# A change to a kernel

A Trainium2 kernel in raw Bass. Each change is traced through the code before it is run; then its result is given, and at the end why.

## The inputs

From the reference program:

~~~python
D_MODEL = 1024
BATCH = 1
SEQ = 256
DEPTH = 2
N_MIXERS = 3
Q_BLOCK = 128
ROPE_THETA = 10000.0
EPS = 1e-6
MAX_POS_OFFSET = 1024
SB_HEADS = 16
SB_HEAD_DIM = D_MODEL // SB_HEADS
MLA_HEADS = 16
MLA_Q_RANK = 384
MLA_KV_RANK = 256
MLA_NOPE = 64
MLA_ROPE = 32
MLA_V = 64
DIFF_HEADS = 8
DIFF_HEAD_DIM = D_MODEL // (2 * DIFF_HEADS)
N_GROUPS = 4
EXPERTS_PER_GROUP = 4
N_EXPERTS = N_GROUPS * EXPERTS_PER_GROUP
EXPERT_TOPK = 2
EXPERT_FF = 512
kernel_name = 'hybrid_sb_mla_diff_hmoe_adaln'
_drawn_inputs = setup_inputs
def setup_inputs(seed: int = 0) -> dict:
    key = jax.random.key(seed)
    ks = iter(jax.random.split(key, 40))
    def nrm(shape, scale):
        return jax.random.normal(next(ks), shape, jnp.float32) * scale
    D = D_MODEL
    n_sb = len(range(0, DEPTH, N_MIXERS))
    n_mla = len(range(1, DEPTH, N_MIXERS))
    n_diff = len(range(2, DEPTH, N_MIXERS))
    x = nrm((BATCH, SEQ, D), 1.0)
    c = nrm((BATCH, D), 1.0)
    positions = jnp.arange(SEQ, dtype=jnp.int32)[None, :] + jax.random.randint(
        next(ks), (BATCH, 1), 0, MAX_POS_OFFSET, dtype=jnp.int32)
    gate_offset = jnp.zeros((6 * D,), jnp.float32).at[2 * D:3 * D].set(1.0).at[5 * D:].set(1.0)
    lat_w = MLA_Q_RANK + MLA_KV_RANK + MLA_ROPE
    return {
        'x': x,
        'c': c,
        'positions': positions,
        'norm_mix_g': 1.0 + nrm((DEPTH, D), 0.1),
        'norm_ffn_g': 1.0 + nrm((DEPTH, D), 0.1),
        'ada_w': nrm((DEPTH, D, 6 * D), 0.1 * D ** -0.5),
        'ada_b': nrm((DEPTH, 6 * D), 0.02) + gate_offset,
        'sb_w_qkv': nrm((n_sb, D, 3 * D), D ** -0.5),
        'sb_w_o': nrm((n_sb, D, D), D ** -0.5),
        'mla_w_in': nrm((n_mla, D, lat_w), D ** -0.5),
        'mla_g_q': 1.0 + nrm((n_mla, MLA_Q_RANK), 0.1),
        'mla_g_kv': 1.0 + nrm((n_mla, MLA_KV_RANK), 0.1),
        'mla_w_q_up': nrm((n_mla, MLA_Q_RANK, MLA_HEADS * (MLA_NOPE + MLA_ROPE)), MLA_Q_RANK ** -0.5),
        'mla_w_kv_up': nrm((n_mla, MLA_KV_RANK, MLA_HEADS * (MLA_NOPE + MLA_V)), MLA_KV_RANK ** -0.5),
        'mla_w_o': nrm((n_mla, MLA_HEADS * MLA_V, D), (MLA_HEADS * MLA_V) ** -0.5),
        'diff_w_qkv': nrm((n_diff, D, 3 * D), D ** -0.5),
        'diff_lam_q1': nrm((n_diff, DIFF_HEAD_DIM), 0.1),
        'diff_lam_k1': nrm((n_diff, DIFF_HEAD_DIM), 0.1),
        'diff_lam_q2': nrm((n_diff, DIFF_HEAD_DIM), 0.1),
        'diff_lam_k2': nrm((n_diff, DIFF_HEAD_DIM), 0.1),
        'diff_g_sub': 1.0 + nrm((n_diff, 2 * DIFF_HEAD_DIM), 0.1),
        'diff_w_o': nrm((n_diff, D, D), D ** -0.5),
        'moe_w_group': nrm((DEPTH, D, N_GROUPS), D ** -0.5),
        'moe_b_group': nrm((DEPTH, N_GROUPS), 0.01),
        'moe_w_router': nrm((DEPTH, D, N_EXPERTS), D ** -0.5),
        'moe_b_router': nrm((DEPTH, N_EXPERTS), 0.01),
        'moe_w_gate_up': nrm((DEPTH, N_EXPERTS, D, 2 * EXPERT_FF), D ** -0.5),
        'moe_w_down': nrm((DEPTH, N_EXPERTS, EXPERT_FF, D), EXPERT_FF ** -0.5),
        'final_g': 1.0 + nrm((D,), 0.1),
    }
def setup_inputs(seed=0):
    import zlib
    import numpy as np
    out = dict(_drawn_inputs(seed))
    spreads = {}
    factors = {'moe_b_router': 12.466}
    for name, (base, spread) in spreads.items():
        noise = np.random.default_rng([zlib.crc32(name.encode()), seed]).standard_normal(out[name].shape)
        drawn = base * np.exp(spread * noise) if base else spread * noise
        out[name] = __import__('jax').numpy.asarray(drawn.astype(out[name].dtype))
    for name, factor in factors.items():
        out[name] = (out[name] * factor).astype(out[name].dtype)
    return out
~~~

## The kernel

This version passes the check below. Parts that the changes do not touch are left out, as marked.

~~~python
from contextlib import ExitStack
import concourse.bass as bass
# ... lines 3 to 8 stand in the diff
AX = mybir.AxisListType
P = 128
D = 1024
T = 256
KD = D // P
TT = T // P
HEADS = 16
DH = 64
QR, KVR, ROPE = 384, 256, 32
QK = DH + ROPE
NE, NG, EPG = 16, 4, 4
FF = 512
MOD = 6 * D // P
# ... lines 22 to 27 stand in the diff
TWO0 = 20
TLAT = TWO0 + 8
TUP = TLAT + 6
# ... lines 31 to 34 left out
def build(nc, x, c, positions, norm_mix_g, norm_ffn_g, ada_w, ada_b, sb_w_qkv, sb_w_o,
# ... lines 36 to 46 left out
    def chunk(name, slot, src, k, n):
        uses[slot] += 1
        where[name] = (slot, uses[slot], k, n)
        stream.append((name, slot, src, k, n))
    def cols(w, a, b):
        return w[:, a:b].rearrange("(k p) n -> p k n", p=P)
# ... lines 53 to 57 left out
    for n, (kind, i) in enumerate([("ada0", i) for i in range(4)] + qkv_order + ada_rest):
        if kind in ("q", "k", "v"):
# ... lines 60 to 66 left out
    first = [len(stream), 0]
    base = [list(uses), 0]
# ... lines 69 to 79 stand in the diff
    base[1] = list(uses)
    with ExitStack() as ctx:
        def sb(name, shape, dt=F32):
# ... lines 83 to 95 stand in the diff
        neg_tri = sb("neg_tri", [P, P])
        strict = sb("strict", [P, P])
# ... lines 98 to 101 left out
        prio = sb("prio", [P, 4])
# ... lines 103 to 113 left out
        sc = [[sb(f"sc{i}_{b}", [P, 384]) for b in range(2)] for i in range(5)]
        st = [sb(f"st{b}", [P, 8]) for b in range(2)]
# ... lines 116 to 126 stand in the diff
        raw_rope = [OT[:, 0, :], OT[:, 1, :], OT[:, 2, :], OT[:, 3, :], OT[:, 5, :]]
        ang, turns, sin_part = sc[3][0][:, 0:T], sc[3][1][:, 0:T], OT[:, 6, :]
        hg = [QT[:, 0:4, :], QT[:, 4:8, :]]
        silu = [sc[0][b][:, 0:T] for b in range(2)]
        gate_row = [sc[1][b][:, 0:T] for b in range(2)]
        diag = sc[2][0][:, 0:T].rearrange("p (t n) -> p t n", t=TT)
        GU = [[ring[3 * b + i][:, :].rearrange("p (k n) -> p k n", k=4) for i in range(2)] for b in range(2)]
        q_nope_w = ring[3][:, 0:3 * D].rearrange("p (k n) -> p k n", k=3)
# ... lines 135 to 140 stand in the diff
        pool_chain = sem("pool_chain")
        packed = sem("packed")
# ... lines 143 to 147 left out
        loaded = [sem(f"loaded{s}") for s in range(SLOTS)]
        x_turned = sem("x_turned")
        x_ready = sem("x_ready")
# ... lines 151 to 159 left out
        tile_done = sem("tile_done")
# ... lines 161 to 178 left out
        aT_ready = sem("aT_ready")
        rope_ready = sem("rope_ready")
# ... lines 181 to 194 stand in the diff
        used_up = {}
        for n in range(4):
# ... lines 197 to 199 left out
        for half in range(2):
            used_up[("k", half)] = (tile_done, 10 * half + 4)
            used_up[("q", half)] = (tile_done, 10 * half + 8)
            used_up[("v", half)] = (tile_done, 10 * half + 10)
            used_up[("wo0", half)] = (tile_done, TWO0 + 4 * half + 4)
# ... lines 205 to 210 stand in the diff
            return ring[slot][:, 0:k * n].rearrange("p (k n) -> p k n", k=k)
        def wait_weights(eng, name):
            slot, use, _, _ = where[name]
            eng.wait_ge(loaded[slot], 16 * use)
        def wait_tiles(eng, last):
            for kind in "va":
                count = owner[:last + 1].count(kind)
                if count:
                    eng.wait_ge(tile_kept[kind], count)
        block = ctx.enter_context(nc.Block())
        @block.sync
        def _(sp):
# ... lines 223 to 238 left out
            def experts(layer):
# ... lines 240 to 243 left out
                with sp.Fori(1, NE // 2) as i:
                    for b in range(2):
                        for part in range(3):
                            if part < 2:
                                sp.wait_ge(gu_done, i * 8 + (64 * layer + 4 * b - 4))
                            else:
                                sp.wait_ge(down_done, i * 2 + (17 * layer + b))
                            load_expert_part(layer, b, part, bass.ds(i * 2 + b, 1))
                for b in range(2):
                    before[3 * b] = before[3 * b + 1] = (gu_done, 64 * layer + 4 * (NE - 1 + b))
# ... lines 254 to 259 stand in the diff
            for entry in stream[first[0]:first[1]]:
                load(entry)
            experts(1)
            sp.wait_ge(y_ready, 4)
            sp.dma_start(out[0].rearrange("(t p) d -> p t d", p=P), V[:, :, :]).then_inc(stored, 16)
            sp.wait_ge(stored, 16)
        @block.gpsimd
        def _(pool):
# ... lines 268 to 275 left out
            nc.gpsimd.affine_select(out=ident[:, :], in_=ident[:, :], compare_op=ALU.not_equal, fill=1.0, base=0,
                                    pattern=[[-1, P]], channel_multiplier=1).then_inc(consts, 1)
            nc.gpsimd.memset(ones[:, :], 1.0).then_inc(consts, 1)
            pool.dma_start(pos_i, positions.broadcast_to([P, T])).then_inc(small_loaded, 16)
            pool.dma_start(freq[:, :], inv_freq.rearrange("(p o) -> p o", o=1)).then_inc(small_loaded, 16)
            for l in range(2):
                pool.dma_start(wr[:, l, :, 0:NG], moe_w_group[l].rearrange("(k p) n -> p k n", p=P)).then_inc(small_loaded, 16)
# ... lines 283 to 288 stand in the diff
                nc.gpsimd.memset(prio[:, j:j + 1], float(4 - j))
            nc.gpsimd.memset(neg_tri[:, :], -1.0)
            nc.gpsimd.memset(strict[:, :], 1.0)
            nc.gpsimd.memset(bias_strict[:, :], 0.0)
# ... lines 293 to 298 stand in the diff
                                    pattern=[[1, P]], channel_multiplier=-1)
            for part in (0, 256):
                nc.gpsimd.affine_select(out=bias_strict[:, part:part + P], in_=bias_strict[:, part:part + P],
                                        compare_op=ALU.is_gt, fill=NEG, base=0, pattern=[[1, P]],
                                        channel_multiplier=-1)
# ... lines 304 to 309 left out
            nc.gpsimd.affine_select(out=halves[:, :, 1, :], in_=halves[:, :, 1, :], compare_op=ALU.not_equal,
                                    fill=1.0, base=0, pattern=[[-32, 4], [-1, 16]],
                                    channel_multiplier=1).then_inc(consts, 1)
            for h in range(HEADS):
                pool.wait_ge(sp_ready, h + 1)
                for at in (0, 256):
                    ins = nc.gpsimd.tensor_tensor(sc[2][h % 2][:, at:at + P], sc[2][h % 2][:, at:at + P],
# ... lines 317 to 337 stand in the diff
                    nc.gpsimd.tensor_copy(q_nope_w[:, :, 512 * i:512 * i + 512].rearrange("p k (h d) -> p k h d", d=DH),
                                          w[:, :, :, 0:DH])
# ... lines 340 to 350 stand in the diff
        @block.tensor
        def _(pe):
# ... lines 353 to 449 left out
            def moe(layer):
# ... lines 451 to 454 left out
                for t in range(TT):
                    for k in range(KD):
# ... lines 457 to 478 stand in the diff
                                                   GU[b][k // 4][:, k % 4, u * FF + f * P:u * FF + (f + 1) * P],
                                                   hT[:, k, :], start=(k == 0), stop=(k == KD - 1))
# ... lines 481 to 492 stand in the diff
            pe.wait_ge(h_ready, 24)
            for i in range(2):
                wait_weights(pe, ("win", i))
            win = [weights(("win", i)) for i in range(2)]
            for j in range(5):
                projection(lambda k: win[k // 4][:, k % 4, j * P:(j + 1) * P], lambda k: hT[:, k, :], KD)
            pe.wait_ge(packed, 2)
# ... lines 500 to 505 left out
            pe.wait_ge(packed, 5)
# ... lines 507 to 510 left out
            for g in range(5):
# ... lines 512 to 518 stand in the diff
            for t in range(TT):
# ... lines 520 to 582 left out
        def _(dve):
            v = nc.vector
            links = [0]
            def link(ins):
                links[0] += 1
                ins.then_inc(dve_chain, 1)
                dve.wait_ge(dve_chain, links[0])
# ... lines 590 to 673 left out
            def residual_tiles(first, layer, ready):
                for d in range(KD):
                    j = first + d
                    dve.wait_ge(tile_done, j + 1)
                    v.scalar_tensor_tensor(out=xT[:, d, :], in0=banks[j % 4][:, 0:T],
                                           scalar=mod[:, layer, 16 + d:17 + d], in1=xT[:, d, :],
# ... lines 680 to 753 stand in the diff
                for j in range(lo, hi):
                    if owner[j] == "v":
                        dst, n = latent_place(j)
                        dve.wait_ge(tile_done, j + 1)
# ... lines 758 to 812 left out
        def _(act):
            s = nc.scalar
            links = [0]
            def link(ins):
                links[0] += 1
                ins.then_inc(act_chain, 1)
                act.wait_ge(act_chain, links[0])
# ... lines 820 to 835 left out
            for h in range(HEADS + 2):
                if h < HEADS:
# ... lines 838 to 843 left out
                    s.activation(e, e, ACT.Ln, bias=1.0).then_inc(soft_ready, 1)
                if h >= 2:
# ... lines 846 to 849 left out
                    s.activation(sc[3][g % 2][:, :], sc[4][g % 2][:, :], ACT.Exp).then_inc(a_ready, 1)
            def moe(layer):
# ... lines 852 to 869 stand in the diff
            root(3)
            def keep(lo, hi):
                for j in range(lo, hi):
                    if owner[j] == "a":
                        dst, n = latent_place(j)
                        act.wait_ge(tile_done, j + 1)
                        s.activation(dst, banks[j % 4][:, 0:n], ACT.Copy).then_inc(tile_kept["a"], 1)
# ... lines 877 to 915 left out
    half = _np.arange(0, ROPE, 2, dtype=_np.float32) / _np.float32(ROPE)
    arrays["in_inv_freq"] = _np.tile(_np.float32(THETA) ** (-half), 2 * P // ROPE).astype(_np.float32)
    for name, a in arrays.items():
        args.append(nc.dram_tensor(name, a.shape, _mybir.dt.from_np(a.dtype), kind="ExternalInput").ap())
# ... lines 920 to 923 left out
~~~

## The check

Each version is built for the chip and then run in the instruction-level simulator with its race detector on. The run must end, and the outputs must be finite and agree with the reference within bounds. A version can fail by a data race, a semaphore race, a deadlock, NaN or inf, wrong values, a read of memory that it has not written, or a refusal by the build. The simulator fills memory that was never written with NaN and refuses most reads of bytes that still belong to an earlier tile.

## Change 1, to the kernel above

~~~diff
--- before.py
+++ after.py
@@ -3,6 +3,7 @@
 import numpy as np
 from concourse import mybir
 F32 = mybir.dt.float32
+F32R = mybir.dt.float32r
 I32 = mybir.dt.int32
 ALU = mybir.AluOpType
 ACT = mybir.ActivationFunctionType
@@ -22,6 +23,8 @@
 EPS = 1e-6
 THETA = 10000.0
 NEG = -1.0e30
+CAP = 64
+FEW = CAP
 SLOTS = 8
 SLOT = 4096
 TQKV = 0
@@ -69,11 +72,11 @@
     for s in range(6):
         uses[s] += NE // 2
     for i in range(2):
-        chunk(("win", i), 6 + i, mla_w_in[0][512 * i:512 * i + 512].rearrange("(k p) n -> p k n", p=P), 4,
+        chunk(("win", i), i, mla_w_in[0][512 * i:512 * i + 512].rearrange("(k p) n -> p k n", p=P), 4,
               QR + KVR + ROPE)
+    chunk(("kvup", 0), 2, cols(mla_w_kv_up[0], 0, 2048), KVR // P, 2048)
     for i in range(2):
-        chunk(("qup", i), i, cols(mla_w_q_up[0], 768 * i, 768 * i + 768), QR // P, 768)
-    chunk(("kvup", 0), 2, cols(mla_w_kv_up[0], 0, 2048), KVR // P, 2048)
+        chunk(("qup", i), 6 + i, cols(mla_w_q_up[0], 768 * i, 768 * i + 768), QR // P, 768)
     for i in range(2):
         chunk(("wo1", i), 6 + i, cols(mla_w_o[0], 512 * i, 512 * i + 512), KD, 512)
     first[1] = len(stream)
@@ -83,13 +86,17 @@
             return ctx.enter_context(nc.sbuf_tensor(name, shape, dt))
         def sem(name):
             return ctx.enter_context(nc.semaphore(name))
-        ring = [sb(f"ring{s}", [P, SLOT]) for s in range(SLOTS)]
+        end = nc.sbuf_usable_end // 64 * 64
+        side = [end - 2 * 4 * SLOT, end - 4 * SLOT]
+        def at(name, shape, dt, offset):
+            return nc.alloc_sbuf_tensor_at(name, shape, dt, offset=offset)
+        ring = [sb(f"ring{s}", [P, SLOT]) for s in range(SLOTS - 2)]
+        ring += [at(f"ring{6 + n}", [P, SLOT], F32, side[n]) for n in range(2)]
         xT = sb("xT", [P, KD, T])
         hT = sb("hT", [P, KD, T])
-        QT = sb("QT", [P, 8, T])
-        KT = sb("KT", [P, 8, T])
-        V = sb("V", [P, TT, D])
-        OT = sb("OT", [P, 8, T])
+        big = sb("big", [P, 4 * 8 * T])
+        QT, KT, OT = (big[:, n * 8 * T:(n + 1) * 8 * T].rearrange("p (k t) -> p k t", k=8) for n in (0, 1, 3))
+        V = big[:, 2 * 8 * T:3 * 8 * T].rearrange("p (t n) -> p t n", t=TT)
         ident = sb("ident", [P, P])
         ones = sb("ones", [P, P])
         neg_ones = sb("neg_ones", [P, P])
@@ -116,11 +123,16 @@
         wr = sb("wr", [P, 2, KD, NG + NE])
         br = sb("br", [P, 2, NG + NE])
         lg = sb("lg", [P, TT, NG + NE])
-        rt = sb("rt", [P, 12, 16])
+        mask = sb("mask", [P, TT, NE])
+        slot_no = sb("slot_no", [P, CAP])
+        slot_i = sb("slot_i", [P, CAP], I32)
+        most = sb("most", [P, 1])
+        most_i = sb("most_i", [P, 1], I32)
+        slot_gate = sb("slot_gate", [P, NE // 2])
         gates = sb("gates", [P, TT, NE])
         k_rope = sb("k_rope", [P, T])
         x_nat = V
-        sq = V[:, :, :].rearrange("p t (k n) -> p (t k) n", n=T)
+        sq = V.rearrange("p t (k n) -> p (t k) n", n=T)
         lat = OT
         q_rope = [hT[:, 5, :], hT[:, 6, :], hT[:, 7, :], bias_strict[:, 0:T]]
         pos_i = sc[4][0][:, 0:T].bitcast(I32)
@@ -135,6 +147,13 @@
         q_rope_w = KT[:, 0:6, :].rearrange("p (k a) t -> p k (a t)", k=3)
         k_nope_w = ring[4][:, 0:2 * D].rearrange("p (k n) -> p k n", k=2)
         k_rope_w = ring[4][:, 2 * D:2 * D + KD * P].rearrange("p (k n) -> p k n", k=KD)
+        tok = [at(f"tok{n}", [P, TT, D], F32R, side[0] + n * 4 * TT * D) for n in range(2)]
+        Y = [tok[n][:, 0, :] for n in range(2)]
+        pick = at("pick", [P, TT, NE * CAP], F32R, side[1])
+        pick_T = at("pick_T", [P, NE // 2, T], F32R, side[1] + 4 * TT * NE * CAP)
+        XG = big[:, :].rearrange("p (k s) -> p k s", k=KD)
+        hs = [sc[2][b][:, 0:4 * CAP].rearrange("p (f s) -> p f s", f=4) for b in range(2)]
+        act_s = [sc[0][b][:, 0:CAP] for b in range(2)]
         DN = [ring[3 * b + 2][:, :].rearrange("p (k n) -> p k n", k=4) for b in range(2)]
         banks = [ctx.enter_context(nc.psum_tensor(f"bank{b}", [P, 512], F32)) for b in range(8)]
         consts = sem("consts")
@@ -181,14 +200,39 @@
         logit_done = sem("logit_done")
         route_in = sem("route_in")
         route_out = sem("route_out")
-        diag_ready = sem("diag_ready")
-        gate_done = sem("gate_done")
-        gate_ready = sem("gate_ready")
         gu_done = sem("gu_done")
-        silu_ready = sem("silu_ready")
-        gu_read = sem("gu_read")
-        hg_ready = sem("hg_ready")
         down_done = sem("down_done")
+        hn_turned = sem("hn_turned")
+        hn_high = sem("hn_high")
+        hn_ready = sem("hn_ready")
+        mask_ready = sem("mask_ready")
+        rank_done = sem("rank_done")
+        most_ready = sem("most_ready")
+        gates_ready = sem("gates_ready")
+        acc_done = sem("acc_done")
+        class PerLayer:
+            def __init__(self, layer):
+                def own(name):
+                    return sem(f"{name}_{layer}")
+                self.diag_ready = own("diag_ready")
+                self.gate_done = own("gate_done")
+                self.gate_ready = own("gate_ready")
+                self.silu_ready = own("silu_ready")
+                self.gu_read = own("gu_read")
+                self.hg_ready = own("hg_ready")
+                self.pick_ready = own("pick_ready")
+                self.slot_gate_done = own("slot_gate_done")
+                self.slot_gate_ready = own("slot_gate_ready")
+                self.pick_turned = own("pick_turned")
+                self.pick_T_ready = own("pick_T_ready")
+                self.gathered = own("gathered")
+                self.kept = {"v": own("gather_kept_vector"), "a": own("gather_kept_scalar")}
+                self.act_ready = own("act_ready")
+                self.hs_ready = own("hs_ready")
+                self.y_high = own("y_high")
+                self.y_done = own("y_done")
+                self.scattered = own("scattered")
+        per_layer = [PerLayer(layer) for layer in range(2)]
         y_turned = sem("y_turned")
         y_ready = sem("y_ready")
         stored = sem("stored")
@@ -205,6 +249,7 @@
             used_up[("win", half)] = (tile_done, TUP)
             used_up[("qup", half)] = (packed, 5)
             used_up[("wo1", half)] = (tile_done, TWO1 + 4 * half + 4)
+            used_up[("win", half)] = (tile_done, TUP)
         used_up[("kvup", 0)] = (tile_done, TWO1)
         def weights(name):
             slot, _, k, n = where[name]
@@ -254,6 +299,7 @@
                     before[3 * b + 2] = (down_done, 17 * layer + NE + b)
                 before[3] = (tile_done, TUP + 8)
                 before[4] = (tile_done, TKV + 8)
+                before[6] = before[7] = (x_ready, 5 + layer)
             for entry in stream[:first[0]]:
                 load(entry)
             experts(0)
@@ -283,6 +329,7 @@
                 pool.dma_start(wr[:, l, :, NG:], moe_w_router[l].rearrange("(k p) n -> p k n", p=P)).then_inc(small_loaded, 16)
                 pool.dma_start(br[:, l, 0:NG], moe_b_group[l:l + 1].broadcast_to([P, NG])).then_inc(small_loaded, 16)
                 pool.dma_start(br[:, l, NG:], moe_b_router[l:l + 1].broadcast_to([P, NE])).then_inc(small_loaded, 16)
+            nc.gpsimd.iota(slot_i[:, :], pattern=[[1, CAP]], base=1, channel_multiplier=0)
             nc.gpsimd.memset(zeros[:, :], 0.0)
             nc.gpsimd.memset(neg_ones[:, :], -1.0)
             for j in range(4):
@@ -293,6 +340,7 @@
             nc.gpsimd.memset(bias_causal[:, :], 0.0)
             nc.gpsimd.memset(rot[:, :], 0.0).then_inc(pool_chain, 1)
             pool.wait_ge(pool_chain, 2)
+            nc.gpsimd.tensor_copy(slot_no[:, :], slot_i[:, :])
             nc.gpsimd.affine_select(out=neg_tri[:, :], in_=neg_tri[:, :], compare_op=ALU.is_ge, fill=0.0, base=0,
                                     pattern=[[-1, P]], channel_multiplier=1)
             nc.gpsimd.affine_select(out=strict[:, :], in_=strict[:, :], compare_op=ALU.is_gt, fill=0.0, base=0,
@@ -317,21 +365,28 @@
                                                   strict[:, :], ALU.mult)
                 ins.then_inc(spm_ready, 1)
             def gate_experts(layer):
-                with pool.Fori(0, NE // 2) as i:
-                    for b in range(2):
-                        e0 = NE * layer + b
-                        pool.wait_ge(gate_ready, i * 2 + (e0 + 1))
-                        for f in range(4):
-                            pool.wait_ge(gu_read, i * 8 + (65 * layer + 4 * b + f + 2))
-                            nc.gpsimd.tensor_tensor(hg[b][:, f, :], hg[b][:, f, :], gate_row[b],
-                                                    ALU.mult).then_inc(hg_ready, 1)
+                q = per_layer[layer]
+                pool.wait_ge(most_ready, layer + 1)
+                with pool.If(pool.value_load(most_i[0:1, 0:1], min_val=0, max_val=T) > FEW):
+                    with pool.Fori(0, NE // 2) as i:
+                        for b in range(2):
+                            pool.wait_ge(q.gate_ready, i * 2 + (b + 1))
+                            for f in range(4):
+                                pool.wait_ge(q.gu_read, i * 8 + (4 * b + f + 2))
+                                nc.gpsimd.tensor_tensor(hg[b][:, f, :], hg[b][:, f, :], gate_row[b],
+                                                        ALU.mult).then_inc(q.hg_ready, 1)
             def pack_mixer1():
                 pool.wait_ge(gu_done, 4 * NE)
+                pool.wait_ge(down_done, 1 + NE)
                 for i in range(2):
                     wait_weights(pool, ("win", i))
                     nc.gpsimd.tensor_copy(
                         k_rope_w[:, 4 * i:4 * i + 4, :].rearrange("p k (c r) -> p k c r", c=4),
                         weights(("win", i))[:, :, QR + KVR:].unsqueeze(2).broadcast_to([P, 4, 4, ROPE])).then_inc(packed, 1)
+                wait_weights(pool, ("kvup", 0))
+                nc.gpsimd.tensor_copy(k_nope_w.rearrange("p k (h d) -> p k h d", d=DH),
+                                      weights(("kvup", 0)).rearrange("p k (h d) -> p k h d", d=2 * DH)[:, :, :, 0:DH]) \
+                    .then_inc(packed, 1)
                 for i in range(2):
                     wait_weights(pool, ("qup", i))
                     w = weights(("qup", i)).rearrange("p k (h d) -> p k h d", d=QK)
@@ -340,11 +395,7 @@
                     ins = nc.gpsimd.tensor_copy(
                         q_rope_w[:, :, 256 * i:256 * i + 256].rearrange("p k (h d) -> p k h d", d=ROPE),
                         w[:, :, :, DH:QK])
-                    ins.then_inc(packed, 1 + i)
-                wait_weights(pool, ("kvup", 0))
-                nc.gpsimd.tensor_copy(k_nope_w.rearrange("p k (h d) -> p k h d", d=DH),
-                                      weights(("kvup", 0)).rearrange("p k (h d) -> p k h d", d=2 * DH)[:, :, :, 0:DH]) \
-                    .then_inc(packed, 1)
+                    ins.then_inc(packed, 1)
             gate_experts(0)
             pack_mixer1()
             gate_experts(1)
@@ -457,22 +508,49 @@
                         mm = pe.matmul(banks[7][:, t * 32:t * 32 + NG + NE], hT[:, k, t * P:(t + 1) * P],
                                        wr[:, layer, k, :], start=(k == 0), stop=(k == KD - 1))
                 mm.then_inc(logit_done, 1)
+                for t in range(TT):
+                    for half in range(2):
+                        for k in range(4):
+                            tr = pe.transpose(banks[2 * t + half][:, k * P:(k + 1) * P],
+                                              hT[:, 4 * half + k, t * P:(t + 1) * P], ident[:, :])
+                        tr.then_inc(hn_turned, 1)
+                pe.wait_ge(mask_ready, layer + 1)
+                for t in range(TT):
+                    at = banks[6][:, t * NE:(t + 1) * NE]
+                    if t:
+                        pe.matmul(at, ones[:, :], mask[:, 0, :], start=True, stop=False)
+                    pe.matmul(at, strict[:, :], mask[:, t, :], start=(t == 0), stop=True)
+                pe.matmul(banks[6][:, 32:32 + NE], ones[:, :], mask[:, 0, :], start=True, stop=False)
+                pe.matmul(banks[6][:, 32:32 + NE], ones[:, :], mask[:, 1, :], start=False,
+                          stop=True).then_inc(rank_done, 1)
+                pe.wait_ge(hn_ready, 4 * (layer + 1))
+                pe.wait_ge(most_ready, layer + 1)
+                few = pe.value_load(most_i[0:1, 0:1], min_val=0, max_val=T)
+                with pe.If(few > FEW):
+                    clear_accumulators()
+                    dense_experts(layer)
+                with pe.Else():
+                    sparse_experts(layer)
+                pe.drain().then_inc(acc_done, 1)
+            def clear_accumulators():
                 for b in range(4):
                     mm = pe.matmul(banks[b][:, :], zeros[:, :], zeros[:, :].unsqueeze(1).broadcast_to([P, 4, P]),
                                    start=True, stop=False, skip_group_check=True)
                 mm.then_inc(down_done, 1)
-                pe.wait_ge(gu_read, 65 * layer + 1)
+            def dense_experts(layer):
+                q = per_layer[layer]
+                pe.wait_ge(q.gu_read, 1)
                 with pe.Fori(0, NE // 2) as i:
                     for b in range(2):
-                        pe.wait_ge(diag_ready, i * 2 + (NE * layer + b + 1))
+                        pe.wait_ge(q.diag_ready, i * 2 + (b + 1))
                         for t in range(TT):
                             mm = pe.matmul(banks[6][:, t * P:(t + 1) * P], ones[:, :], diag[:, t, :],
                                            start=True, stop=True)
-                        mm.then_inc(gate_done, 1)
+                        mm.then_inc(q.gate_done, 1)
                         for part in range(2):
                             pe.wait_ge(loaded[3 * b + part], i * 16 + 16 * (base[layer][3 * b + part] + 1))
                         for f in range(4):
-                            pe.wait_ge(gu_read, i * 8 + (65 * layer + 4 * b + f))
+                            pe.wait_ge(q.gu_read, i * 8 + (4 * b + f))
                             for u in range(2):
                                 for k in range(KD):
                                     mm = pe.matmul(banks[4 + f % 2][:, u * T:(u + 1) * T],
@@ -481,12 +559,88 @@
                             mm.then_inc(gu_done, 1)
                         pe.wait_ge(loaded[3 * b + 2], i * 16 + 16 * (base[layer][3 * b + 2] + 1))
                         for f in range(4):
-                            pe.wait_ge(hg_ready, i * 8 + (64 * layer + 4 * b + f + 1))
+                            pe.wait_ge(q.hg_ready, i * 8 + (4 * b + f + 1))
                             for d in range(KD):
                                 mm = pe.matmul(banks[d // 2][:, (d % 2) * T:(d % 2 + 1) * T],
                                                DN[b][:, f, d * P:(d + 1) * P], hg[b][:, f, :],
                                                start=False, stop=False, skip_group_check=True)
                         mm.then_inc(down_done, 1)
+            def gate_up(layer, i, b, first=False):
+                q = per_layer[layer]
+                for part in range(2):
+                    pe.wait_ge(loaded[3 * b + part], i * 16 + 16 * (base[layer][3 * b + part] + 1))
+                tokens = bass.ds(i * (2 * CAP) + b * CAP, CAP)
+                for f in range(4):
+                    if not (first and f < 2):
+                        pe.wait_ge(q.hs_ready, i * 8 + (4 * b + f - 1))
+                    for u in range(2):
+                        for k in range(KD):
+                            mm = pe.matmul(banks[4 + f % 2][:, u * CAP:(u + 1) * CAP],
+                                           GU[b][k // 4][:, k % 4, u * FF + f * P:u * FF + (f + 1) * P],
+                                           XG[:, k, tokens], start=(k == 0), stop=(k == KD - 1))
+                    mm.then_inc(gu_done, 1)
+            def down(layer, i, b):
+                q = per_layer[layer]
+                pe.wait_ge(loaded[3 * b + 2], i * 16 + 16 * (base[layer][3 * b + 2] + 1))
+                pe.wait_ge(q.y_done, i * 2)
+                for f in range(4):
+                    pe.wait_ge(q.hs_ready, i * 8 + (4 * b + f + 1))
+                    for half in range(2):
+                        mm = pe.matmul(banks[6 + half][CAP * b:CAP * (b + 1), :], hs[b][:, f, :],
+                                       DN[b][:, f, 512 * half:512 * half + 512], start=(f == 0), stop=(f == 3))
+                mm.then_inc(down_done, 1)
+            def scatter(layer, i):
+                q = per_layer[layer]
+                pe.wait_ge(q.y_done, i * 2 + 2)
+                for part in range(2):
+                    for d in range(KD):
+                        mm = pe.matmul(banks[d // 2][:, (d % 2) * T:(d % 2 + 1) * T], Y[part][:, d * P:(d + 1) * P],
+                                       pick_T[:, bass.ds(i, 1), :].rearrange("p a t -> p (a t)"),
+                                       start=False, stop=False, skip_group_check=True)
+                mm.then_inc(q.scattered, 1)
+            def sparse_experts(layer):
+                q = per_layer[layer]
+                pe.wait_ge(q.pick_ready, 1)
+                pe.wait_ge(gates_ready, layer + 1)
+                for p in range(NE // 2):
+                    for t in range(TT):
+                        mm = pe.matmul(banks[7][:, 2 * p:2 * p + 2], pick[:, t, p * P:(p + 1) * P].bitcast(F32),
+                                       gates[:, t, 2 * p:2 * p + 2], start=(t == 0), stop=(t == 1))
+                mm.then_inc(q.slot_gate_done, 1)
+                for b in range(4):
+                    for n in range(4):
+                        p, t = 2 * b + n // 2, n % 2
+                        tr = pe.transpose(banks[b][:, n * P:(n + 1) * P], pick[:, t, p * P:(p + 1) * P].bitcast(F32),
+                                          ident[:, :])
+                    tr.then_inc(q.pick_turned, 1)
+                pe.wait_ge(q.slot_gate_ready, 1)
+                for half in range(2):
+                    for d in range(KD):
+                        n = KD * half + d
+                        if n >= 4:
+                            pe.wait_ge(q.kept["va"[n % 2]], (n - 4) // 2 + 1)
+                        for t in range(TT):
+                            for part in range(2):
+                                mm = pe.matmul(banks[4 + n % 4][:, :], tok[part][:, t, d * P:(d + 1) * P],
+                                               pick[:, t, half * 512:half * 512 + 512], start=(t + part == 0),
+                                               stop=(t + part == 2))
+                        mm.then_inc(q.gathered, 1)
+                pe.wait_ge(q.pick_T_ready, 4)
+                clear_accumulators()
+                for kind in "va":
+                    pe.wait_ge(q.kept[kind], KD)
+                gate_up(layer, 0, 0, first=True)
+                with pe.Fori(0, NE // 2 - 1) as i:
+                    down(layer, i, 0)
+                    gate_up(layer, i, 1)
+                    down(layer, i, 1)
+                    gate_up(layer, i + 1, 0)
+                    scatter(layer, i)
+                last = NE // 2 - 1
+                down(layer, last, 0)
+                gate_up(layer, last, 1)
+                down(layer, last, 1)
+                scatter(layer, last)
             moe(0)
             pe.wait_ge(sq_ready, 3)
             sum_squares(range(KD))
@@ -512,7 +666,6 @@
                 wait_tiles(pe, TUP + 8 + g if g < 4 else TUP + 11)
                 projection(lambda k: rot[:, :], lambda k: raw_rope[g], 1)
             wait_weights(pe, ("kvup", 0))
-            pe.wait_ge(packed, 6)
             kvup = weights(("kvup", 0)).rearrange("p k (h d) -> p k h d", d=2 * DH)
             for p in range(8):
                 projection(lambda k: k_nope_w[:, k, p * P:(p + 1) * P], lambda k: hT[:, 3 + k, :], 2)
@@ -680,74 +833,134 @@
                                            op0=ALU.mult, op1=ALU.add).then_inc(tile_kept["v"], 1)
                 dve.wait_ge(tile_kept["v"], nth[first + KD - 1])
             residual_tiles(TWO0, 0, 8)
+            def field(n, *dims):
+                at = sc[3 + n // 12][0][:, (n % 12) * 32:(n % 12) * 32 + 32].rearrange("p (t n) -> p t n", t=TT)
+                return at[:, :, 0:dims[0]] if dims else at[:, :, 0]
+            def spread(a, n):
+                return a.unsqueeze(2).broadcast_to([P, TT, n])
             def first_of(hot, vals, top):
-                eq, best = rt[:, 3, 0:4], rt[:, 4, 0:1]
-                link(v.tensor_scalar(eq, vals, top, None, ALU.is_equal))
-                link(v.tensor_tensor(eq, eq, prio[:, :], ALU.mult))
-                link(v.reduce_max(best, eq, AX.X))
-                link(v.tensor_scalar(hot, eq, best, None, ALU.is_equal))
+                eq, best = field(0, 4), field(1)
+                link(v.tensor_tensor(eq, vals, spread(top, 4), ALU.is_equal))
+                link(v.tensor_tensor(eq, eq, prio[:, :].unsqueeze(1).broadcast_to([P, TT, 4]), ALU.mult))
+                link(v.tensor_reduce(best, eq, AX.X, ALU.max))
+                link(v.tensor_tensor(hot, eq, spread(best, 4), ALU.is_equal))
+            def by_group(a):
+                return a.rearrange("p t (g j) -> p t g j", g=NG)
             def moe(layer):
                 norm((2, 6)[layer], gs[:, 1 + 2 * layer, :], mod[:, layer, 24:32])
                 dve.wait_ge(logit_done, layer + 1)
                 link(v.tensor_tensor(lg[:, :, :],
                                      banks[7][:, 0:64].rearrange("p (t n) -> p t n", t=2)[:, :, 0:NG + NE],
                                      br[:, layer, :].unsqueeze(1).broadcast_to([P, TT, NG + NE]), ALU.add))
+                g, e = lg[:, :, 0:NG], lg[:, :, NG:]
+                gmax, group, picked, ein = field(2), field(3, 4), field(4, 16), field(5, 4)
+                m1, m2, hot1, hot2, rest, both = field(6), field(7), field(8, 4), field(9, 4), field(10, 4), field(11, 4)
+                gdiff, gexp, mdiff, mexp = field(12, 4), field(13, 4), field(14), field(15)
+                gsum, w1, w2 = field(16), field(17), field(18)
+                link(v.tensor_reduce(gmax, g, AX.X, ALU.max))
+                v.tensor_tensor(gdiff, g, spread(gmax, NG), ALU.subtract).then_inc(route_in, 1)
+                first_of(group, g, gmax)
+                link(v.tensor_tensor(by_group(picked), by_group(e),
+                                     group.unsqueeze(3).broadcast_to([P, TT, NG, EPG]), ALU.mult))
+                link(v.tensor_reduce(ein, picked.rearrange("p t (g j) -> p t j g", g=NG), AX.X, ALU.add))
+                link(v.tensor_reduce(m1, ein, AX.X, ALU.max))
+                first_of(hot1, ein, m1)
+                link(v.scalar_tensor_tensor(out=rest, in0=hot1, scalar=NEG, in1=ein, op0=ALU.mult, op1=ALU.add))
+                link(v.tensor_reduce(m2, rest, AX.X, ALU.max))
+                first_of(hot2, rest, m2)
+                v.tensor_tensor(mdiff, m2, m1, ALU.subtract).then_inc(route_in, 1)
+                link(v.tensor_tensor(both, hot1, hot2, ALU.add))
+                v.tensor_tensor(by_group(mask[:, :, :]), both.unsqueeze(2).broadcast_to([P, TT, NG, EPG]),
+                                group.unsqueeze(3).broadcast_to([P, TT, NG, EPG]), ALU.mult).then_inc(mask_ready, 1)
                 for t in range(TT):
-                    g, e = lg[:, t, 0:NG], lg[:, t, NG:]
-                    gmax, gneg, gsum, gw = (rt[:, 0, q:q + 1] for q in range(4))
-                    group = rt[:, 2, 0:4]
-                    link(v.reduce_max(gmax, g, AX.X))
-                    v.tensor_scalar(gneg, gmax, -1.0, None, ALU.mult).then_inc(route_in, 1)
-                    dve.wait_ge(route_out, 4 * layer + 2 * t + 1)
-                    link(v.reciprocal(gw, gsum))
-                    first_of(group, g, gmax)
-                    picked = rt[:, 6, 0:16].rearrange("p (g j) -> p g j", g=NG)
-                    link(v.tensor_tensor(picked, e.rearrange("p (g j) -> p g j", g=NG),
-                                         group.unsqueeze(2).broadcast_to([P, NG, EPG]), ALU.mult))
-                    ein = rt[:, 7, 0:4]
-                    link(v.tensor_reduce(ein, picked.rearrange("p g j -> p j g"), AX.X, ALU.add))
-                    m1, m2, dm, w1, w2, ex = (rt[:, 8, q:q + 1] for q in range(6))
-                    hot1, hot2, rest = rt[:, 9, 0:4], rt[:, 10, 0:4], rt[:, 11, 0:4]
-                    link(v.reduce_max(m1, ein, AX.X))
-                    first_of(hot1, ein, m1)
-                    link(v.scalar_tensor_tensor(out=rest, in0=hot1, scalar=NEG, in1=ein, op0=ALU.mult, op1=ALU.add))
-                    link(v.reduce_max(m2, rest, AX.X))
-                    first_of(hot2, rest, m2)
-                    v.tensor_tensor(dm, m2, m1, ALU.subtract).then_inc(route_in, 1)
-                    dve.wait_ge(route_out, 4 * layer + 2 * t + 2)
-                    link(v.tensor_scalar(w1, ex, 1.0, None, ALU.add))
-                    link(v.reciprocal(w1, w1))
-                    link(v.tensor_tensor(w1, w1, gw, ALU.mult))
-                    link(v.tensor_tensor(w2, w1, ex, ALU.mult))
-                    link(v.tensor_scalar(hot1, hot1, w1, None, ALU.mult))
-                    link(v.scalar_tensor_tensor(out=hot1, in0=hot2, scalar=w2, in1=hot1, op0=ALU.mult, op1=ALU.add))
-                    ins = v.tensor_tensor(gates[:, t, :].rearrange("p (g j) -> p g j", g=NG),
-                                          hot1.unsqueeze(1).broadcast_to([P, NG, EPG]),
-                                          group.unsqueeze(2).broadcast_to([P, NG, EPG]), ALU.mult)
-                    if t == 0:
-                        link(ins)
-                ins.then_inc(gu_read, 1)
-                dve.wait_ge(gu_read, 65 * layer + 1)
-                with dve.Fori(0, NE // 2) as i:
-                    for b in range(2):
-                        dve.wait_ge(gate_done, i * 2 + (NE * layer + b))
-                        v.tensor_tensor(diag, ident[:, :].unsqueeze(1).broadcast_to([P, TT, P]),
-                                        gates[:, :, bass.ds(i * 2 + b, 1)].broadcast_to([P, TT, P]),
-                                        ALU.mult).then_inc(diag_ready, 1)
-                        dve.wait_ge(gate_done, i * 2 + (NE * layer + b + 1))
-                        v.tensor_copy(gate_row[b], banks[6][:, 0:T]).then_inc(gate_ready, 1)
-                        dve.wait_ge(down_done, i * 2 + (17 * layer + b))
-                        for f in range(4):
-                            dve.wait_ge(silu_ready, i * 8 + (64 * layer + 4 * b + f + 1))
-                            v.tensor_tensor(hg[b][:, f, :], silu[f % 2], banks[4 + f % 2][:, T:2 * T],
-                                            ALU.mult).then_inc(gu_read, 1)
-                dve.wait_ge(down_done, 17 * (layer + 1))
+                    for half in range(2):
+                        n = 2 * t + half
+                        dve.wait_ge(hn_high, 4 * layer + n + 1)
+                        v.tensor_tensor(tok[1][:, t, 512 * half:512 * half + 512], banks[n][:, :],
+                                        tok[0][:, t, 512 * half:512 * half + 512].bitcast(F32),
+                                        ALU.subtract).then_inc(hn_ready, 1)
+                dve.wait_ge(rank_done, layer + 1)
+                link(v.tensor_reduce(most[:, :], banks[6][:, 32:32 + NE], AX.X, ALU.max))
+                v.tensor_copy(most_i[:, :], most[:, :]).then_inc(most_ready, 1)
+                dve.wait_ge(route_out, 2 * layer + 2)
+                link(v.tensor_reduce(gsum, gexp, AX.X, ALU.add))
+                link(v.scalar_tensor_tensor(out=w1, in0=mexp, scalar=1.0, in1=gsum, op0=ALU.add, op1=ALU.mult))
+                link(v.reciprocal(w1, w1))
+                link(v.tensor_tensor(w2, w1, mexp, ALU.mult))
+                link(v.tensor_tensor(hot1, hot1, spread(w1, 4), ALU.mult))
+                link(v.tensor_tensor(hot2, hot2, spread(w2, 4), ALU.mult))
+                link(v.tensor_tensor(hot1, hot1, hot2, ALU.add))
+                v.tensor_tensor(by_group(gates[:, :, :]), hot1.unsqueeze(2).broadcast_to([P, TT, NG, EPG]),
+                                group.unsqueeze(3).broadcast_to([P, TT, NG, EPG]), ALU.mult).then_inc(gates_ready, 1)
+                dve.wait_ge(gates_ready, layer + 1)
+                dve.wait_ge(most_ready, layer + 1)
+                few = dve.value_load(most_i[0:1, 0:1], min_val=0, max_val=T)
+                with dve.If(few > FEW):
+                    dense_experts(layer)
+                with dve.Else():
+                    sparse_experts(layer)
+                dve.wait_ge(acc_done, layer + 1)
                 for d in range(KD):
                     ins = v.scalar_tensor_tensor(out=xT[:, d, :], in0=banks[d // 2][:, (d % 2) * T:(d % 2 + 1) * T],
                                                  scalar=mod[:, layer, 40 + d:41 + d], in1=xT[:, d, :],
                                                  op0=ALU.mult, op1=ALU.add)
                 ins.then_inc(x_ready, 1)
                 dve.wait_ge(x_ready, 5 + layer)
+            def dense_experts(layer):
+                q = per_layer[layer]
+                link(v.tensor_copy(most[:, :], ident[:, 0:1]))
+                v.tensor_copy(most[:, :], ident[:, 0:1]).then_inc(q.gu_read, 1)
+                with dve.Fori(0, NE // 2) as i:
+                    for b in range(2):
+                        dve.wait_ge(q.gate_done, i * 2 + b)
+                        v.tensor_tensor(diag, ident[:, :].unsqueeze(1).broadcast_to([P, TT, P]),
+                                        gates[:, :, bass.ds(i * 2 + b, 1)].broadcast_to([P, TT, P]),
+                                        ALU.mult).then_inc(q.diag_ready, 1)
+                        dve.wait_ge(q.gate_done, i * 2 + (b + 1))
+                        v.tensor_copy(gate_row[b], banks[6][:, 0:T]).then_inc(q.gate_ready, 1)
+                        dve.wait_ge(down_done, i * 2 + (17 * layer + b))
+                        for f in range(4):
+                            dve.wait_ge(q.silu_ready, i * 8 + (4 * b + f + 1))
+                            v.tensor_tensor(hg[b][:, f, :], silu[f % 2], banks[4 + f % 2][:, T:2 * T],
+                                            ALU.mult).then_inc(q.gu_read, 1)
+            def sparse_experts(layer):
+                q = per_layer[layer]
+                rank = field(19, 16)
+                link(v.scalar_tensor_tensor(out=rank, in0=banks[6][:, 0:32].rearrange("p (t n) -> p t n", t=TT),
+                                            scalar=1.0, in1=mask[:, :, :], op0=ALU.add, op1=ALU.mult))
+                for t in range(TT):
+                    ins = v.tensor_tensor(pick[:, t, :].rearrange("p (e s) -> p e s", e=NE),
+                                          rank[:, t, :].unsqueeze(2).broadcast_to([P, NE, CAP]),
+                                          slot_no[:, :].unsqueeze(1).broadcast_to([P, NE, CAP]), ALU.is_equal)
+                ins.then_inc(q.pick_ready, 1)
+                dve.wait_ge(q.slot_gate_done, 1)
+                for b in range(2):
+                    r = slice(CAP * b, CAP * (b + 1))
+                    ins = v.tensor_copy(slot_gate[r, :], banks[7][r, b:NE:2])
+                ins.then_inc(q.slot_gate_ready, 1)
+                for b in range(0, 4, 2):
+                    dve.wait_ge(q.pick_turned, b + 1)
+                    v.tensor_copy(pick_T[:, 2 * b:2 * b + 2, :], banks[b][:, :].rearrange("p (a t) -> p a t", a=2)) \
+                        .then_inc(q.pick_T_ready, 1)
+                for n in range(0, 2 * KD, 2):
+                    dve.wait_ge(q.gathered, n + 1)
+                    v.tensor_copy(XG[:, n % KD, 512 * (n // KD):512 * (n // KD) + 512],
+                                  banks[4 + n % 4][:, :]).then_inc(q.kept["v"], 1)
+                with dve.Fori(0, NE // 2) as i:
+                    for b in range(2):
+                        dve.wait_ge(down_done, i * 2 + (17 * layer + b))
+                        for f in range(4):
+                            dve.wait_ge(q.act_ready, i * 8 + (4 * b + f + 1))
+                            v.tensor_tensor(hs[b][:, f, :], act_s[f % 2], banks[4 + f % 2][:, CAP:2 * CAP],
+                                            ALU.mult).then_inc(q.hs_ready, 1)
+                        r = slice(CAP * b, CAP * (b + 1))
+                        for half in range(2):
+                            dve.wait_ge(q.y_high, i * 4 + (2 * b + half + 1))
+                            ins = v.scalar_tensor_tensor(
+                                out=Y[1][r, 512 * half:512 * half + 512], in0=banks[6 + half][r, :],
+                                scalar=slot_gate[r, bass.ds(i, 1)],
+                                in1=Y[0][r, 512 * half:512 * half + 512].bitcast(F32), op0=ALU.mult, op1=ALU.subtract)
+                        ins.then_inc(q.y_done, 1)
             moe(0)
             norm(3, gs[:, 2, :], mod[:, 1, 0:8])
             def keep(lo, hi):
@@ -852,18 +1065,52 @@
                 act.wait_ge(tile_kept["v"], nth[(TWO0, TWO1)[layer] + KD - 1])
                 s.activation(sq[:, :, :], xT[:, :, :], ACT.Square).then_inc(sq_ready, 1)
                 root((2, 6)[layer])
-                for t in range(TT):
-                    act.wait_ge(route_in, 4 * layer + 2 * t + 1)
-                    s.activation(rt[:, 1, 0:4], lg[:, t, 0:NG], ACT.Exp, bias=rt[:, 0, 1:2],
-                                 accum_out=rt[:, 0, 2:3]).then_inc(route_out, 1)
-                    act.wait_ge(route_in, 4 * layer + 2 * t + 2)
-                    s.activation(rt[:, 8, 5:6], rt[:, 8, 2:3], ACT.Exp).then_inc(route_out, 1)
+                act.wait_ge(route_in, 2 * layer + 1)
+                s.activation(sc4_field(1), sc4_field(0), ACT.Exp).then_inc(route_out, 1)
+                for n in range(4):
+                    act.wait_ge(hn_turned, 4 * layer + n + 1)
+                    s.activation(tok[0][:, n // 2, 512 * (n % 2):512 * (n % 2) + 512], banks[n][:, :],
+                                 ACT.Copy).then_inc(hn_high, 1)
+                act.wait_ge(route_in, 2 * layer + 2)
+                s.activation(sc4_field(3)[:, :, 0], sc4_field(2)[:, :, 0], ACT.Exp).then_inc(route_out, 1)
+                act.wait_ge(most_ready, layer + 1)
+                few = act.value_load(most_i[0:1, 0:1], min_val=0, max_val=T)
+                with act.If(few > FEW):
+                    dense_experts(layer)
+                with act.Else():
+                    sparse_experts(layer)
+            def sc4_field(n):
+                at = sc[4][0][:, n * 32:n * 32 + 32].rearrange("p (t n) -> p t n", t=TT)
+                return at[:, :, 0:4]
+            def dense_experts(layer):
+                q = per_layer[layer]
                 with act.Fori(0, NE // 2) as i:
                     for b in range(2):
                         for f in range(4):
                             act.wait_ge(gu_done, i * 8 + (64 * layer + 4 * b + f + 1))
-                            act.wait_ge(gu_read, i * 8 + (65 * layer + 4 * b + f))
-                            s.activation(silu[f % 2], banks[4 + f % 2][:, 0:T], ACT.Silu).then_inc(silu_ready, 1)
+                            act.wait_ge(q.gu_read, i * 8 + (4 * b + f))
+                            s.activation(silu[f % 2], banks[4 + f % 2][:, 0:T], ACT.Silu).then_inc(q.silu_ready, 1)
+            def sparse_experts(layer):
+                q = per_layer[layer]
+                for b in range(1, 4, 2):
+                    act.wait_ge(q.pick_turned, b + 1)
+                    s.activation(pick_T[:, 2 * b:2 * b + 2, :], banks[b][:, :].rearrange("p (a t) -> p a t", a=2),
+                                 ACT.Copy).then_inc(q.pick_T_ready, 1)
+                for n in range(1, 2 * KD, 2):
+                    act.wait_ge(q.gathered, n + 1)
+                    s.activation(XG[:, n % KD, 512 * (n // KD):512 * (n // KD) + 512], banks[4 + n % 4][:, :],
+                                 ACT.Copy).then_inc(q.kept["a"], 1)
+                with act.Fori(0, NE // 2) as i:
+                    for b in range(2):
+                        for f in range(4):
+                            act.wait_ge(gu_done, i * 8 + (64 * layer + 4 * b + f + 1))
+                            s.activation(act_s[f % 2], banks[4 + f % 2][:, 0:CAP], ACT.Silu).then_inc(q.act_ready, 1)
+                        act.wait_ge(down_done, i * 2 + (17 * layer + b + 2))
+                        act.wait_ge(q.scattered, i)
+                        r = slice(CAP * b, CAP * (b + 1))
+                        for half in range(2):
+                            s.activation(Y[0][r, 512 * half:512 * half + 512], banks[6 + half][r, :], ACT.Copy,
+                                         scale=slot_gate[r, bass.ds(i, 1)]).then_inc(q.y_high, 1)
             moe(0)
             act.wait_ge(x_ready, 5)
             s.activation(sq[:, :, :], xT[:, :, :], ACT.Square).then_inc(sq_ready, 1)
~~~

### Trace

1. Hunks in order.
   - Constants: F32R, CAP=64, FEW=64.
   - Stream: `win` moves to slots 0/1, `kvup` comes before `qup`, `qup` moves to slots 6/7.
   - SBUF: ring6/7 sit at fixed `side` offsets; QT, KT, V, OT become views of `big`; `rt` is replaced by `mask`, `slot_no`, `slot_i`, `most`, `most_i`, `slot_gate`. tok, pick, pick_T overlay ring6/7, XG overlays `big`, hs and act_s overlay sc[2] and sc[0].
   - Semaphores: `PerLayer` sets, plus hn_*, mask_ready, rank_done, most_ready, gates_ready, acc_done.
   - SP: `before[6]`, `before[7]` = (x_ready, 5+layer).
   - Pool: iota and cast; `gate_experts` under an If; pack order and `packed` counts.
   - PE: transposes in banks 0-3, ranks in bank 6, If/Else into `dense_experts` or `sparse_experts`; the `packed, 6` wait is removed.
   - DVE: routing on `field` views for both token tiles, then If/Else.
   - ACT: two Exps, high parts, If/Else.

2. Overlay sizes. A ring slot is 4*4096 = 16384 bytes. tok is 2*1024*4 = 8192 bytes each, two of them filling ring6. pick is 2*1024*4 = 8192 and pick_T is 8*256*4 = 8192, filling ring7. XG is 8*1024 = 8192 elements, and so is `big` (4*8*256). hs takes 256 of 384 columns. All fit. The new small tensors (128+256+256+4+4+32 = 680 bytes) are less than the 768 of `rt`, so the total hardly grows.

3. Slots 6/7. Can a load overwrite tok or pick? `qup` waits for x_ready 5, which DVE increments after `acc_done`, and PE increments that from a drain after the last scatter. `wo1` follows on (packed, 5). Pool increments `packed` twice for win, once for kvup, twice for qup: 5. PE waits for 2 and then 5, so kvup (the third) is covered without the removed wait for 6.

4. Slots 0-2. `win` waits gu_done 4*15 = 60 for slots 0 and 1, meaning experts 0 to 14 are finished, and slot 0/1 was last read by expert 14. `kvup` on slot 2 waits down_done 16: one clear plus 15 experts. Both branches yield 64 gu_done and 17 down_done: the sparse one has 1 + 14 + 1 gate_up calls of four tiles and 1 + 16 down increments. Pool packs ring 3/4 and KT after 64 and 17, when XG is no longer read.

5. Ranks in bank 6. Tile 1 does ones·mask0 with start, then strict·mask1. The first start clears bits, not data, so tile 0's finished columns keep their values. `strict[p, i]` is 1 for i > p, so the rank is exclusive; rank+1 times mask matches `slot_no` 1..64. The counts in columns 32:48 are ones·mask0 + ones·mask1, as intended.

6. Routing. `field(12..15)` lies in sc[4][0] at columns 0, 32, 64, 96, which is what `sc4_field(0..3)` names. `w1 = 1/((mexp+1)*gsum)` is the product of the two old reciprocals. route_in and route_out reach 2 per layer, matching `2 * layer + 1` and `+ 2`.

7. Gather. n=4 waits for kept v ≥ 1 (tile 0), n=5 for a ≥ 1 (tile 1), n=15 for a ≥ 6 (tile 11), each being the previous user of its bank. DVE reads `banks[7]` before `slot_gate_ready`, which PE awaits. The F32R operands are written as F32R by ACT and DVE.

8. Expert loop. Tile m = 4e+f waits hs_ready m-1, which frees bank 4+f%2 after tile m-2. For i=0, f=2 that is 1; for a middle trip i=3, b=1, f=0 it is 27; for expert 15, f=3 it is 62. Does PE wait in a circle with ACT? ACT's Y write of pair i needs scattered ≥ i. scatter(i-1) is issued in trip i-1 after gate_up(i, 0), whose hs_ready wait needs only pair i-1's Y and the silus of expert 2i. down(i, 1) writes partitions 64-127 of banks 6/7, and expert (i, 0)'s reads are of rows 0-63. The Trainium skill's PSUM page says accesses to different quadrants of one bank do not collide.

9. `link` inside the new branches. The printed helper does `links[0] += 1`, `ins.then_inc(dve_chain, 1)`, `dve.wait_ge(dve_chain, links[0])`. The number is a Python integer fixed while the program is written out; the semaphore counts what executes. Let it be L when DVE reaches `with dve.If(few > FEW):` in moe(0).
   - The If body is written first. `dense_experts` has `link(v.tensor_copy(most[:, :], ident[:, 0:1]))`: the number becomes L+1, with a wait for L+1.
   - The Else body is written next. `sparse_experts` has `link(v.scalar_tensor_tensor(out=rank, ...))`: the number becomes L+2, with a wait for L+2.
   Only one body runs.

10. Can anything close that gap? If the largest count is at most 64, the sparse body runs: dve_chain goes from L to L+1 and DVE waits for L+2. Nothing printed restores `links[0]` between bodies or adds a compensating increment; the second `tensor_copy` in the dense body increments `q.gu_read`, not dve_chain. DVE stops before pick, PE waits on `pick_ready`, ACT on `pick_turned`.

11. If a count exceeds 64, the dense body runs and its wait for L+1 is met. The Python number is then L+2 while the semaphore is L+1. The next link sets a target of L+3 and reaches only L+2. `moe(1)` certainly calls `link` on `lg`, so DVE stops there at the latest. Either direction of the test ends in a wait that is never met, in layer 0 or soon after.

12. Remaining places. most_i is rewritten in layer 1 only after Pool's `packed` increments have passed through PE and DVE, so its layer 0 reads are over. The per-layer semaphores start at zero and use no layer offset, consistently. ACT's branch functions contain no `link`, so its chain count is unaffected. Lines hidden around norm and the ada slots decide nothing here.

13. Weighing. The layouts, banks and loop counts trace cleanly. The one fault is the chain number advanced by both bodies of an If/Else where only one executes. It does not depend on schedule or on which path the routing selects. The forecast is a hang: the vector engine will wait on `dve_chain` for an increment belonging to the branch not taken.

Verdict before the run: it deadlocks (chance of passing: 6 in 100).

### Result

The version deadlocked.

~~~text
DeadlockException: Deadlock detected!
simulate(): machine quiescent with 27 timeline(s) still parked — deadlock:
  core 0 I-2094: parked on SemWait { wait: SyncWait { sync_type: semaphore, id: 168, ant_name: Some("pick_ready_0"), wait_mode: sem_ge_imm, wait_value: Some(1), wait_reg: None }, receive_overhead_ns: 12 }
  core 0 I-447: parked on SemWait { wait: SyncWait { sync_type: semaphore, id: 152, ant_name: Some("gu_done"), wait_mode: sem_ge_imm, wait_value: Some(64), wait_reg: None }, receive_overhead_ns: 8 }
  core 0 I-4581: parked on SemWait { wait: SyncWait { sync_type: semaphore, id: 103, ant_name: Some("dve_chain"), wait_mode: sem_ge_imm, wait_value: Some(50), wait_reg: None }, receive_overhead_ns: 7 }
[cut]
~~~

## Trying a fix

Steps 9 and 10 found this fault: the message's `dve_chain` wait for 50 is their L+2, and `pick_ready_0` at 1 is the tensor engine behind it. The repair can start both bodies from one link number; restoring it at the Else does so, and no other printed branch links.

~~~diff
--- before.py
+++ after.py
@@ -896,7 +896,9 @@
                 dve.wait_ge(most_ready, layer + 1)
                 few = dve.value_load(most_i[0:1, 0:1], min_val=0, max_val=T)
+                links_before = links[0]
                 with dve.If(few > FEW):
                     dense_experts(layer)
                 with dve.Else():
+                    links[0] = links_before
                     sparse_experts(layer)
                 dve.wait_ge(acc_done, layer + 1)
~~~

Each body holds exactly one link, so both now wait for L+1 and leave the Python number at L+1, equal to the semaphore on either path. The patch adds no semaphore and no memory. The remaining risk is a second fault in the sparse path, which has never run: the gather, the overlays and the half-bank reads. Their counts and bank reuse trace cleanly, so a pass is likely. Chance of passing: 83 in 100.

The patched version passed the check.

The pass confirms the shared link number on the paths that this routing took; layer 0 took the sparse body. It is a cure, adds no order and gives up nothing of the change. Dense-body numbering rests on arithmetic, and the patched version was not run on a chip. The forecast's "which has never run" is too strong: the `rank` write ran in the failing version, before the wait that parked. No other printed place needs mending.

## Why change 1 failed

The rule comes from the code: `link` advances `links[0]` while the program is written, but `dve_chain` rises only when the instruction executes, so without a compensating increment the two bodies of an If/Else must be numbered from one start and end on one number.

Before the change, the links of the vector engine's `moe` stood outside its runtime loop, in code that always ran. A chip would be harmed too: the Trainium skill's page on debugging hangs names unsatisfiable semaphore waits as a cause.

The trace in hindsight. The forecast of the trace was right. Step 9 decided it, with L+1 for the dense body and L+2 for the sparse one. Step 10's stop of the tensor engine on `pick_ready` is confirmed. Its scalar-engine stop on `pick_turned` is not among the printed parks.

The rechecked numbers of steps 2, 3, 4 and 8 hold: 680 bytes against 768, five `packed` increments, `gu_done` 60, `down_done` 16, and `hs_ready` 1, 27 and 62.

The dense-path failure of step 11 was not seen in the failing run; its arithmetic holds, and the restored number closes that direction too. The failing run stopped before the gather and the expert loop. The patched version keeps those lines and passed through them at least in layer 0, which supports steps 7 and 8. Step 12 leaves norm and the ada slots to left-out lines.

To carry over. When a helper numbers its semaphore waits with a Python counter and its calls move into the two bodies of a runtime If/Else, count the increments on each executed path against the numbers written for both bodies, inside the branches and at the first call after them.
